# A change to a kernel

A Trainium2 kernel in raw Bass. Each change is traced through the code before it is run; then its result is given, and at the end why.

## The inputs

From the reference program:

~~~python
D_MODEL = 1024
BATCH = 1
SEQ = 128
DEPTH = 2
DEC_BATCH = 1
DEC_SEQ = 256
PAST_LEN = 128
GRID_W = 64
HEAD_DIM = 64
N_HEADS_NA = 8
WIN_ROWS = 8
WIN_COLS = 16
N_HEADS_SWA = 4
N_KV_SWA = 2
SWA_RADIUS = 128
SWA_BLOCK = 128
N_HEADS_RET = 4
RET_CHUNK = 128
CTX_Q_BLOCK = 128
WIDTH_NA = N_HEADS_NA * HEAD_DIM
WIDTH_SWA = N_HEADS_SWA * HEAD_DIM
WIDTH_KV_SWA = N_KV_SWA * HEAD_DIM
WIDTH_RET = N_HEADS_RET * HEAD_DIM
IN_SPLITS = (WIDTH_NA, WIDTH_NA, WIDTH_NA, WIDTH_SWA, WIDTH_KV_SWA, WIDTH_KV_SWA,
             WIDTH_RET, WIDTH_RET, WIDTH_RET, WIDTH_RET, D_MODEL, D_MODEL, D_MODEL)
IN_COLS = sum(IN_SPLITS)
N_GROUPS = 4
EXPERTS_PER_GROUP = 4
N_EXPERTS = N_GROUPS * EXPERTS_PER_GROUP
TOP_K_EXPERT = 2
D_EXPERT = D_MODEL // 4
ROPE_BASE = 10000.0
EPS = 1e-6
kernel_name = "hybrid_dit_natten_swa_retention_hmoe_step"
F32 = jnp.float32
~~~

The reference program's inputs, by name, type and shape:

~~~text
x_prompt: float32 [1, 128, 1024]
x_sample: float32 [1, 256, 1024]
c: float32 [1, 1024]
cache_na_k: float32 [1, 2, 8, 128, 64]
cache_na_v: float32 [1, 2, 8, 128, 64]
cache_swa_k: float32 [1, 2, 2, 128, 64]
cache_swa_v: float32 [1, 2, 2, 128, 64]
state_ret: float32 [1, 2, 2, 4, 64, 64]
c_ctx: float32 [1024]
ada_w: float32 [2, 1024, 6144]
ada_b: float32 [2, 6144]
norm1_g: float32 [2, 1024]
norm2_g: float32 [2, 1024]
w_in: float32 [2, 1024, 6144]
na_rpb: float32 [2, 8, 15, 31]
swa_sink: float32 [2, 4]
ret_decay: float32 [2, 2, 4]
ret_norm_g: float32 [2, 256]
w_br_na: float32 [2, 512, 1024]
w_br_swa: float32 [2, 256, 1024]
w_br_ret: float32 [2, 256, 1024]
w_out: float32 [2, 1024, 1024]
router_group_w: float32 [2, 1024, 4]
router_group_b: float32 [2, 4]
router_expert_w: float32 [2, 1024, 16]
router_expert_b: float32 [2, 16]
w_gate: float32 [2, 16, 1024, 256]
w_up: float32 [2, 16, 1024, 256]
w_down: float32 [2, 16, 256, 1024]
final_norm_g: float32 [1024]
~~~

## The kernel

This version passes the check below. Parts that the changes do not touch are left out, as marked.

~~~python
from contextlib import ExitStack
import numpy as np
import concourse.bass as bass
from concourse import mybir
F32 = mybir.dt.float32
F32R = mybir.dt.float32r
U32 = mybir.dt.uint32
I32 = mybir.dt.int32
ALU = mybir.AluOpType
ACT = mybir.ActivationFunctionType
AX_X = mybir.AxisListType.X
P = 128
D = 1024
DEPTH = 2
TILES = 3
TOK = TILES * P
KT = D // P
GRID_W = 64
HD = 64
# ... lines 20 to 24 left out
N_EXP, N_GRP, D_EXP = 16, 4, 256
IN_COLS = 6144
EPS = 1e-6
NEG = -1e30
CAP = 96
EXTRA = 7
ALL_BLOCKS = N_EXP + EXTRA
BLOCKS = -(-ALL_BLOCKS * CAP // P)
QA, KA, VA, QS, KS, VS, QR, KR, VR, GR = 0, 512, 1024, 1536, 1792, 1920, 2048, 2304, 2560, 2816
Z_COLS = 3072
CH = 256
SLOTS = 4
Z_CHUNKS = Z_COLS // CH
# ... lines 38 to 62 left out
EXPERT_SLOTS = SLOTS + 4
# ... lines 64 to 85 left out
C_IDENT, C_COS, C_SIN = 0, 128, 192
# ... lines 87 to 91 left out
C_BEFORE = 1108
C_ONE = 1236
C_BLOCK = 1237
C_GROUP = 1253
# ... lines 96 to 98 left out
C_END = 1412
# ... lines 100 to 140 left out
def build(nc, a, out):
    ctx = ExitStack()
    with ctx:
        def sb(name, shape, dtype=F32):
            return ctx.enter_context(nc.sbuf_tensor(name, shape, dtype))
        def sem(name):
            return ctx.enter_context(nc.semaphore(name))
        x = sb("x", [P, TILES, D])
        h_hi = sb("h_hi", [P, KT, TOK], F32R)
# ... lines 150 to 152 left out
        arena = sb("arena", [P, 60 * 256])
        hT = arena[:, 0:KT * TOK].rearrange("p (k n) -> p k n", k=KT)
        zt = arena[:, 0:TILES * Z_COLS].rearrange("p (t c) -> p t c", t=TILES)
        def gate_tile(f):
            if f < 3:
                at = (1, 2, 0)[f] * Z_COLS + KA
            elif f < 18:
                at = 9216 + (0, 1, 4, 5, 2, 3, 6, 7, 8, 9, 10, 11, 12, 13, 14)[f - 3] * TOK
            elif f < 21:
                at = (f - 18) * Z_COLS + KA + TOK
            else:
                at = (f - 21) * Z_COLS + KR
# ... lines 165 to 168 left out
        ret_g = arena[:, 14976:15232]
        bias_turned = arena[:, 11904:11904 + HEADS_NA * 384].rearrange("p (h c) -> p h c", c=384)
        xg = arena[0:CAP, 0:4096].rearrange("p (b c) -> p b c", b=4)
        yb = arena[0:CAP, 4096:8192].rearrange("p (b c) -> p b c", b=4)
# ... lines 173 to 179 stand in the diff
        r16 = arena[:, 4328:4520].rearrange("p (n t e) -> p n t e", n=4, t=TILES)
        lo = arena[:, 4520:4580].rearrange("p (t c) -> p t c", t=TILES)
        rmod = arena[:, 4608:4656].rearrange("p (t e) -> p t e", e=16)
        hot_rmod = arena[:, 4656:4752].rearrange("p (k t e) -> p k t e", k=2, e=16)
        lane = arena[:, 4752:4758].rearrange("p (k t) -> p k t", k=2)
# ... lines 185 to 191 stand in the diff
        yg = arena[:, 0:6144].rearrange("p (k t c) -> p k t c", k=2, t=TILES)
        ring = sb("ring", [P, SLOTS, KT, CH])
        def slot_tile(slot):
# ... lines 195 to 197 left out
            at = arena[:, 10496 + 2048 * n:10496 + 2048 * (n + 1)] if n < 2 else biasT[:, 2048 * (n - 2):2048 * (n - 1)]
# ... lines 199 to 207 left out
        xn = work[:, 0:3072].rearrange("p (t c) -> p t c", t=TILES)
# ... lines 209 to 219 left out
        cst = sb("cst", [P, C_END])
# ... lines 221 to 233 left out
        shift = sb("shift", [P, 2, KT, 2])
        scale = sb("scale", [P, 2, KT, 2])
        ssq = sb("ssq", [P, 2 * TILES])
        msq = sb("msq", [P, TILES])
        rstd = sb("rstd", [P, TILES])
        ssq12 = sb("ssq12", [P, 12])
        msq12 = sb("msq12", [P, 12])
        rstd12 = sb("rstd12", [P, 12])
        mhalf = sb("mhalf", [P, 12])
        zero1 = sb("zero1", [P, 1])
        rw = sb("rw", [P, KT, 20])
        rb = sb("rb", [P, 20])
# ... lines 246 to 266 left out
        token_i = ctx.enter_context(nc.sbuf_tensor("token_i", [P, ALL_BLOCKS], U32))
        extra_i = ctx.enter_context(nc.sbuf_tensor("extra_i", [1, EXTRA + 2], I32))
        fing = biasT[:, 0:D]
        ps = ctx.enter_context(nc.psum_tensor("ps", [P, 8, 512], F32))
        ident = cst[:, C_IDENT:C_IDENT + P]
# ... lines 272 to 289 left out
        mod_ready = sem("mod_ready")
        gb_psum, GB = sem("gb_psum"), 8
        gb_ready = sem("gb_ready")
        x_ready, XR = sem("x_ready"), 6
        out_tile = sem("out_tile")
        x_half = sem("x_half")
# ... lines 296 to 305 stand in the diff
        whi_ready, wlo_ready = sem("whi_ready"), sem("wlo_ready")
# ... lines 307 to 342 left out
        ret_ssq = sem("ret_ssq")
        rsq_ready = sem("rsq_ready")
# ... lines 345 to 352 left out
        zT_part = sem("zT_part")
# ... lines 354 to 360 stand in the diff
        hot_ready = sem("hot_ready")
        rank_psum = sem("rank_psum")
# ... lines 363 to 367 left out
        tokens_ready = sem("tokens_ready")
# ... lines 369 to 400 left out
        SCALED = (0, 1, 2, 3, 8, 9, 13, 14)
# ... lines 402 to 408 left out
        MODS = [(0, 0), (0, 1), (0, 3), (0, 4), (1, 0), (1, 1), (1, 3), (1, 4)]
# ... lines 410 to 415 stand in the diff
        def gate_weights(w, q):
            return w[:, q % 2].rearrange("p k c -> p (k c)").rearrange("p (k n) -> p k n", n=P)
        def hi_quarter(eng, l, seg, c, q):
# ... lines 419 to 422 left out
            if q == 1:
                before = (seg, l, c - 1) if c else {"z": ("out", l - 1, 3), "g": ("z", l, Z_CHUNKS - 1),
# ... lines 425 to 429 left out
            if seg in ("g", "br"):
                j, k0 = q // 2, 4 * (q % 2)
# ... lines 432 to 434 left out
        def lo_quarter(eng, l, seg, c, q):
            n = SPLIT[seg] + c
            eng.wait_ge(whi_ready, l * QUARTERS + (4 * n + q + 1))
            if seg in ("g", "br"):
                j, k0 = q // 2, 4 * (q % 2)
# ... lines 440 to 519 left out
        def _(pe):
# ... lines 521 to 548 left out
            def broadcast_attn_gate(l, n):
                pe.wait_ge(ada_row, ADA_ROW[l, 2] + 1)
                if n:
                    pe.wait_ge(gb_ready, l * GB + n)
                at = row_of(l, 2) + n % 2 * 512
                pe.matmul(ps[:, 7, :], cst[:, C_GROUP + n // 2:C_GROUP + n // 2 + 1].to_broadcast([P, P]),
                          mrow[:, at:at + 512], start=True, stop=True).then_inc(gb_psum, 1)
# ... lines 556 to 572 stand in the diff
            pe.wait_ge(cst_loaded, 16)
            pe.wait_ge(gains_loaded, 16 * 4 * DEPTH)
            pe.transpose(ps[:, 7, 0:96], gain_rows, cst[0:96, C_IDENT:C_IDENT + 96]).then_inc(cols_psum, 1)
            ada_chunk(0, 1, 0)
            ada_chunk(0, 1, 1)
# ... lines 578 to 591 stand in the diff
                        pe.wait_ge(small_loaded, l * SMALL_L + SMALL_L)
                        pe.wait_ge(mod_ready, MODS.index((l, 3)) + 1)
                    for n, bank in enumerate(BIAS_BANK):
# ... lines 595 to 841 left out
                for s in range(4):
                    for q in range(4):
# ... lines 844 to 847 left out
                        for t in range(TILES):
                            for n, (zx, wx) in enumerate(((h_hi, w_hi), (h_hi, w_lo), (h_lo, w_hi))):
                                mm = pe.matmul(ps[:, 3 * (s // 2) + t, :], zx[:, k, t * P:(t + 1) * P],
                                               wx[:, q % 2].rearrange("p k c -> p (k c)"),
                                               start=(k == 0 and n == 0), stop=(k == KT - 1 and n == 2))
# ... lines 853 to 893 stand in the diff
                                          cst[0:CAP, C_IDENT:C_IDENT + CAP])
# ... lines 895 to 964 left out
        def _(dve):
            count = [0]
            def link(ins):
                count[0] += 1
                ins.then_inc(dve_chain, 1)
            def linked():
                dve.wait_ge(dve_chain, count[0])
            def bcast(ap, shape, axis):
                return ap.unsqueeze(axis).to_broadcast(shape)
# ... lines 974 to 1011 left out
            for l in range(DEPTH):
                def done(item):
                    dve.wait_ge(chunk_done, SEQ[item] + 1)
                def ada_rows(ll, sec, half):
                    done(("ada", ll, sec, 2 * half + 1))
                    at = row_of(ll, sec) + half * 512
                    dve.tensor_copy(mrow[:, at:at + 512], ps[:, ada_bank(ll, sec, half), :]).then_inc(ada_row, 1)
                def attn_gate_rows(n):
                    dve.wait_ge(adab_loaded, l * 64 + 32)
                    dve.wait_ge(gb_psum, l * GB + n + 1 + 1)
                    row = gb[:, n // 2, n % 2 * 512:(n % 2 + 1) * 512]
                    dve.tensor_tensor(row, row, ps[:, 7, :], ALU.add).then_inc(gb_ready, 1)
                def moe_gate_rows():
                    dve.wait_ge(adab_loaded, l * 64 + 64)
# ... lines 1026 to 1032 stand in the diff
                def modulation(ll, sec):
                    m = MODS.index((ll, sec))
                    dve.wait_ge(mod_psum, m + 1)
                    v = ps[:, 7, 0:256].rearrange("p (b j r) -> p j b r", b=2, r=32)[:, :, :, 0:2]
                    which = sec // 3
                    bias = bcast(modb[:, ll, sec - sec // 3, :].rearrange("p (j b) -> p j b", b=2), [P, 4, 2, 2], 3)
                    if sec % 3 == 0:
                        dve.tensor_tensor(shift[:, which].rearrange("p (j b) c -> p j b c", b=2), v, bias, ALU.add).then_inc(mod_ready, 1)
                        return
                    link(dve.tensor_tensor(scale[:, which].rearrange("p (j b) c -> p j b c", b=2), v, bias, ALU.add))
                    linked()
                    dve.scalar_tensor_tensor(out=scale[:, which], in0=scale[:, which], scalar=1.0,
# ... lines 1045 to 1052 stand in the diff
                        mod_row_copy(0, 0)
                        modulation(0, 0)
                        ada_rows(0, 1, 1)
                        mod_row_copy(0, 1)
                        modulation(0, 1)
                    if which == 0:
# ... lines 1059 to 1071 stand in the diff
                    dve.wait_ge(split_hi, l * 4 + r + 1)
                    dve.tensor_tensor(h_lo[:, 2 * r:2 * r + 2, :], hT[:, 2 * r:2 * r + 2, :],
                                      h_hi[:, 2 * r:2 * r + 2, :].bitcast(F32), ALU.subtract).then_inc(split_lo, 1)
# ... lines 1075 to 1088 left out
                def rotated():
                    dve.wait_ge(zt_act, l * ZD + 3)
                    for n, (odd, tab) in enumerate(((0, C_COS), (1, C_SIN), (0, C_SIN), (1, C_COS))):
                        src = zt[:, 1:3, QS + odd:QS + 384:2].rearrange("p t (h i) -> p t h i", i=32)
# ... lines 1093 to 1340 left out
                def x_update(s):
# ... lines 1342 to 1345 left out
                    at = s % 2 * CH
# ... lines 1347 to 1353 left out
                def x_tile(t):
# ... lines 1355 to 1360 left out
                    dve.wait_ge(out_read, l * 5 + 2 + t + 1)
                    dve.scalar_tensor_tensor(out=x[:, t, 512:D], in0=tmp, scalar=0.5, in1=x[:, t, 512:D],
                                             op0=ALU.mult, op1=ALU.add).then_inc(x_ready, 1)
                for s in range(4):
                    for q in range(4):
                        if s or q >= 2:
                            lo_quarter(dve, l, "out", s, q)
                        if s == 2 and q % 2 == 1:
# ... lines 1369 to 1375 stand in the diff
                iota4 = cst[:, C_IOTA:C_IOTA + 4]
                def one_hot(values, n, iota, maximum, tmp, idx, out_hot):
                    link(dve.tensor_reduce(maximum, values, AX_X, ALU.max))
# ... lines 1379 to 1384 left out
                    link(dve.tensor_reduce(idx, tmp, AX_X, ALU.min))
# ... lines 1386 to 1396 stand in the diff
                dve.tensor_tensor(r4[:, 2], g, bcast(r1[:, 0, :], [P, TILES, 4], 2), ALU.subtract).then_inc(router_sub, 1)
                e4 = lo[:, :, 4:20].rearrange("p t (g e) -> p t g e", e=4)
                em = r16[:, 0]
# ... lines 1400 to 1403 left out
                link(dve.tensor_tensor(em.rearrange("p t (g e) -> p t g e", e=4), em.rearrange("p t (g e) -> p t g e", e=4),
                                       bcast(r4[:, 0], [P, TILES, 4, 4], 3), ALU.add))
                linked()
                one_hot(em, 16, iota16, r1[:, 2, :], r16[:, 1], r1[:, 1, :], r16[:, 2])
# ... lines 1408 to 1414 stand in the diff
                linked()
# ... lines 1416 to 1420 left out
                link(dve.reciprocal(r1[:, 6, :], r1[:, 5, :]))
# ... lines 1422 to 1467 stand in the diff
                link(dve.tensor_tensor(first, slot_f[:, :, :], lane, ALU.subtract))
                linked()
                tokens6 = [P, 2 * TILES, ALL_BLOCKS]
                link(dve.tensor_tensor(at_block[:, :, 1], bcast(cst[:, C_BLOCKS:C_BLOCKS + ALL_BLOCKS], tokens6, 1),
                                       bcast(first.rearrange("p k t -> p (k t)"), tokens6, 2), ALU.is_equal))
                dve.tensor_tensor(at_lane.rearrange("p k t n -> p (k t) n"), bcast(cst[:, C_LANE:C_LANE + CAP], [P, 2 * TILES, CAP], 1),
                                  bcast(lane.rearrange("p k t -> p (k t)"), [P, 2 * TILES, CAP], 2), ALU.is_equal).then_inc(places_ready, 1)
# ... lines 1475 to 1487 left out
                link(dve.tensor_copy(extra_i[0:1, 0:1], ends[0:1, 15:16]))
                link(dve.tensor_copy(extra_i[0:1, 1:1 + EXTRA], ownerf[0:1, :]))
# ... lines 1490 to 1498 stand in the diff
                linked()
                def block_gate(b):
                    return dve.scalar_tensor_tensor(out=slot_gate[:, b % 2], in0=gb[0:CAP, 0, :], scalar=slot_ctx[:, b:b + 1],
# ... lines 1502 to 1575 left out
                for t in range(TILES):
                    dve.wait_ge(yg_loaded[t], l * 32 + 32)
                    link(dve.tensor_tensor(yg[:, 0, t], yg[:, 0, t], yg[:, 1, t], ALU.add))
# ... lines 1579 to 1587 stand in the diff
        def _(act):
            act.dma_start(x[:, 0, :], a["x_prompt"][0]).then_inc(x_loaded, 16)
            act.dma_start(x[:, 1:3, :], a["x_sample"][0].rearrange("(t p) d -> p t d", p=P)).then_inc(x_loaded, 16)
            for ll in range(DEPTH):
                at = 48 * ll
                for n, name in enumerate(("norm1_g", "norm2_g")):
                    act.dma_start(gain_rows[at + 8 * n:at + 8 * n + 8, :], a[name][ll].rearrange("(k p) -> k p", p=P)).then_inc(gains_loaded, 16)
# ... lines 1595 to 1607 left out
            def decay(step):
# ... lines 1609 to 1611 left out
                for h in range(h0, h0 + 2):
                    n = ll * 8 + h
                    act.activation(dec[:, ll, h, :], once[:, 256:384], ACT.Exp,
                                   scale=lg[:, n:n + 1]).then_inc(act_init, 1)
                    act.activation(back[:, ll * 4 + h, :], once[:, 384:512], ACT.Exp,
                                   scale=lg[:, n + 4:n + 5]).then_inc(act_init, 1)
            act.wait_ge(x_loaded, 32)
            def squares(ready, by_tile=False):
                for t in range(TILES):
                    act.wait_ge(x_ready, ready - (TILES - 1 - t if by_tile else 0))
# ... lines 1622 to 1644 stand in the diff
                for c in range(Z_CHUNKS):
# ... lines 1646 to 1741 left out
                for t in range(TILES):
                    squares_of_half(0, t).then_inc(ssq_step, 1)
                for t in range(TILES):
                    act.wait_ge(x_ready, l * XR + 2 + t)
                    squares_of_half(1, t).then_inc(ssq_ready, 1)
                norm(1)
# ... lines 1748 to 1754 stand in the diff
                act.activation(r1[:, 4, :], r1[:, 4, :], ACT.Exp).then_inc(router_exp, 1)
                def inputs_copied(e):
# ... lines 1757 to 1759 left out
                    act.activation(hgT[:, e % 2, 0:4, :].rearrange("p k n -> p (k n)"), ps[:, 0, 0:4 * CAP],
                                   ACT.Copy).then_inc(hg_act, 1)
# ... lines 1762 to 1797 left out
                with act.If(extra > 0):
                    act.wait_ge(y_stored[0], l * Y_STORES[0] + Y_STORES[0])
                    with act.Fori(0, EXTRA) as n:
                        row = act.snap(n * CAP + N_EXP * CAP)
                        act.wait_ge(ov_g, l * EXTRA + n + 1)
                        act.activation(act_t[:, 0], ps[:, 2, 0:2 * CAP], ACT.Tanh, scale=0.5).then_inc(ov_t, 1)
                        act.wait_ge(ov_ye, l * EXTRA + n + 1)
                        act.dma_start(a["ys"][bass.ds(row, CAP)], yb[:, 0, :]).then_inc(ov_ys, 16)
# ... lines 1806 to 1808 left out
                    act.sem_inc(ov_ys, 16 * EXTRA)
# ... lines 1810 to 1820 stand in the diff
                loads = [
                    (rw[:, :, 0:4], a["router_group_w"][row].rearrange("a (k p) c -> p (a k) c", p=P)),
                    (rw[:, :, 4:20], a["router_expert_w"][row].rearrange("a (k p) c -> p (a k) c", p=P)),
# ... lines 1824 to 1839 left out
                for rp in range(2):
                    for h in range(HEADS_NA):
# ... lines 1842 to 1844 left out
                        src = bass.AP(tensor=a["na_rpb_flat"].tensor, offset=off,
                                      ap=[[1, GRID_W], [RPB_W, 6], [1, GRID_W]])
                        pool.dma_start(bias_turned[rp * GRID_W:(rp + 1) * GRID_W, h, :].rearrange("p (s c) -> p s c", s=6),
                                     src).then_inc(small_loaded, 16)
            for l in range(DEPTH):
                def gate_bias(section):
                    for c in range(2):
                        pool.dma_start(gb[:, c, :], a["ada_b"][bass.ds(l, 1), section * D:(section + 1) * D].to_broadcast([P, D])
                                       ).then_inc(adab_loaded, 16)
# ... lines 1854 to 1860 stand in the diff
                pool.wait_ge(init_dve, 14)
# ... lines 1862 to 1871 left out
                if l == 0:
                    fill = BLOCKS - N_EXP * CAP // P
                    pool.dma_start(a["ys"][N_EXP * CAP:BLOCKS * P].rearrange("(b p) d -> p b d", p=P),
                                   x[:, 0:1, :].to_broadcast([P, fill, D])).then_inc(filled, 16)
# ... lines 1876 to 1889 stand in the diff
                pool.wait_ge(filled, 16)
                pool.wait_ge(tokens_ready, l + 1)
                pool.wait_ge(xs_stored, l * 16 + 16)
                def load_block(b):
                    pool.indirect_dma_start(xg[:, b % 4, :], None, a["xs"],
                                            bass.IndirectOffsetOnAxis(ap=token_i[0:CAP, b:b + 1], axis=0)).then_inc(xg_loaded[b % 4], 16)
# ... lines 1896 to 1924 left out
                for t in range(TILES):
                    for k in range(2):
# ... lines 1927 to 1933 stand in the diff
            pool.dma_start(out["y_sample"][0].rearrange("(t p) d -> p t d", p=P), xn[:, 1:3, :]).then_inc(stored, 16)
            pool.wait_ge(kv_stored, DEPTH * KV_L)
            pool.wait_ge(state_stored, DEPTH * 16)
# ... lines 1937 to 1952 left out
    for name, shape in _OUTS.items():
# ... lines 1954 to 1959 left out
~~~

## The check

Each version is built for the chip and then run in the instruction-level simulator with its race detector on. The run must end, and the outputs must be finite and agree with the reference within bounds. A version can fail by a data race, a semaphore race, a deadlock, NaN or inf, wrong values, a read of memory that it has not written, or a refusal by the build. The simulator fills memory that was never written with NaN and refuses most reads of bytes that still belong to an earlier tile. The race detector takes semaphore waits and drains, with what follows from them, as order. Queue order serves between TensorE's matmuls and transposes, except in the row-tile case below; on another engine it does not order a compute instruction's write after an earlier compute instruction's read, whatever the distance. It also counts as data races, when nothing orders them, two engines on one PSUM bank and 32-partition quadrant, reads included; two matmuls from different row tiles of one tiling mode into one bank and quadrant; and two Pool instructions in which different Q7 cores both read or both write the same 16 partitions, the cores being counted from each operand's start partition. A wait on an engine's compute instruction covers its earlier compute instructions. Most reads of SBUF or PSUM bytes last written under another tensor's name are refused, padding included.

## Change 1, to the kernel above

~~~diff
--- before.py
+++ after.py
@@ -173,7 +173,7 @@
         hgT = arena[:, 8192:8192+16*CAP].rearrange("p (b k n) -> p b k n", b=2, k=KT)
         act_t = arena[:, 9728:9728+4*CAP].rearrange("p (b c) -> p b c", b=2)
         aT = arena[:, 10112:10112+4*CAP].rearrange("p (b c) -> p b c", b=2)
-        hotsum = arena[:, 4096:4144].rearrange("p (t e) -> p t e", e=16)
+        hotsum = arena[:, 6144:6144 + 144].rearrange("p (t e) -> p t e", e=16)
         e16 = arena[:, 4144:4208].rearrange("p (n e) -> p n e", e=16)
         owner = arena[:, 4208:4208 + 16 * EXTRA].rearrange("p (n e) -> p n e", e=16)
         ownerf = arena[:, 4320:4320 + EXTRA]
@@ -185,7 +185,6 @@
         first = arena[:, 4758:4764].rearrange("p (k t) -> p k t", k=2)
         at_lane = arena[:, 4768:4768 + 6 * CAP].rearrange("p (k t n) -> p k t n", k=2, t=TILES)
         at_block = arena[:, 5536:5536 + 12 * ALL_BLOCKS].rearrange("p (kt v n) -> p kt v n", v=2, n=ALL_BLOCKS)
-        loT = arena[0:20, 6144:6144 + TOK]
         slot_w = arena[0:CAP, 14656:14656 + ALL_BLOCKS]
         slot_ctx = arena[0:CAP, 14688:14688 + ALL_BLOCKS]
         spare = arena[0:1, 14592:14592 + 4 * EXTRA]
@@ -296,10 +295,9 @@
         ssq_ready, SSQ = sem("ssq_ready"), 6
         ssq_step = sem("ssq_step")
         pool_step = sem("pool_step")
-        POOL_L = 3
-        rstd_ready, RS = sem("rstd_ready"), 2
+        rstd_ready, RS = sem("rstd_ready"), 4
         xn_ready, XN = sem("xn_ready"), 6
-        xT_psum, XT = sem("xT_psum"), 16
+        xT_psum, XT = sem("xT_psum"), 32
         hT_dve, HT = sem("hT_dve"), 16
         hT_act = sem("hT_act")
         split_hi, split_lo = sem("split_hi"), sem("split_lo")
@@ -354,7 +352,6 @@
         zT_ready = sem("zT_ready")
         z_hi, z_lo = sem("z_hi"), sem("z_lo")
         out_read = sem("out_read")
-        loT_psum, loT_ready = sem("loT_psum"), sem("loT_ready")
         lo_psum = sem("lo_psum")
         h2_psum = sem("h2_psum")
         h2_ready = sem("h2_ready")
@@ -410,6 +407,27 @@
         MROW = {0: 0, 1: 0, 2: 0, 3: 1, 4: 0, 5: 1}
         def ada_bank(l, sec, half):
             return 5 + half if l == 0 and sec < 2 else 6
+        def turned(l, which, k, c):
+            if (l, which) == (0, 0):
+                return 2 * k + c + 1
+            return l * XT + 16 * which + KT * c + (k | (1 if c else 3)) + 1
+        def normed(l, which, k, c):
+            if (l, which) == (0, 0):
+                return (hT_act if k % 2 else hT_dve), 2 * (k // 2) + c + 1
+            if c == 0:
+                return (hT_act if k // 4 else hT_dve), l * HT + 8 * which + k % 4 + 1
+            return (hT_act if k // 2 % 2 else hT_dve), l * HT + 8 * which + 4 + 2 * (k // 4) + k % 2 + 1
+        def tile_turned(k, t):
+            if t == 0:
+                return ps[:, k // 4, (k % 4) * P:(k % 4 + 1) * P]
+            at = k % 2 * 256 + (t - 1) * P
+            return ps[:, 2 + k // 2, at:at + P]
+        def part_turned(l, which, k, c):
+            if (l, which) == (0, 0):
+                return ps[:, k, P * c:(P, TOK)[c]]
+            if c == 0:
+                return tile_turned(k, 0)
+            return ps[:, 2 + k // 2, k % 2 * 256:k % 2 * 256 + 256]
         def row_of(l, sec):
             return D if (l, sec) == (0, 1) else D * MROW[sec]
         SPLIT = {"z": 0, "g": Z_CHUNKS, "br": Z_CHUNKS + G_CHUNKS, "out": Z_CHUNKS + G_CHUNKS + 4}
@@ -556,17 +574,28 @@
             def broadcast_moe_gate(l):
                 for cnd in range(2):
                     for half in range(2):
-                        pe.matmul(ps[:, 4 + 2 * cnd + half, :], cst[:, C_GROUP + cnd:C_GROUP + cnd + 1].to_broadcast([P, P]),
+                        pe.matmul(ps[:, 2 * cnd + half, :], cst[:, C_GROUP + cnd:C_GROUP + cnd + 1].to_broadcast([P, P]),
                                   mrow[:, row_of(l, 5) + half * 512:row_of(l, 5) + (half + 1) * 512],
                                   start=True, stop=True).then_inc(gb_psum, 1)
-            def norm_transposes(l, which, k0, k1):
-                pe.wait_ge(xn_ready, l * XN + 3 * which + 3)
+            def first_transposes(k0, k1):
+                pe.wait_ge(xn_ready, 3)
                 for k in range(k0, k1):
                     if k == KT - 1:
-                        pe.wait_ge(mod_ready, MODS.index((l, 3 * which + 1)) + 1)
+                        pe.wait_ge(mod_ready, MODS.index((0, 1)) + 1)
                     for t in range(TILES):
                         mm = pe.transpose(ps[:, k, t * P:(t + 1) * P], xn[:, t, k * P:(k + 1) * P], ident)
-                    mm.then_inc(xT_psum, 1)
+                        if t != 1:
+                            mm.then_inc(xT_psum, 1)
+            def norm_transposes(l, which):
+                pe.wait_ge(mod_ready, MODS.index((l, 3 * which + 1)) + 1)
+                for t in range(TILES):
+                    pe.wait_ge(xn_ready, l * XN + 3 * which + t + 1)
+                    if which:
+                        pe.wait_ge(out_read, l * 5 + (5 if t else 2))
+                    for k in range(KT):
+                        mm = pe.transpose(tile_turned(k, t), xn[:, t, k * P:(k + 1) * P], ident)
+                        if t != 1:
+                            mm.then_inc(xT_psum, 1)
             pe.wait_ge(init_dve, 3)
             for c in range(4):
                 ada_chunk(0, 0, c)
@@ -578,14 +607,17 @@
             pe.wait_ge(cols_ready, 1)
             pe.wait_ge(group_ready, 1)
             mod_sums(0, 0)
-            norm_transposes(0, 0, 0, 5)
+            first_transposes(0, 5)
             ada_chunk(0, 1, 2)
             mod_columns(0, 0)
             ada_chunk(0, 1, 3)
             mod_sums(0, 1)
             mod_columns(0, 1)
             for l in range(DEPTH):
-                norm_transposes(l, 0, 0 if l else 5, KT)
+                if l:
+                    norm_transposes(l, 0)
+                else:
+                    first_transposes(5, KT)
                 def bias_rows_turned(part):
                     if part == 0:
                         pe.wait_ge(zt_dve, l * ZD + ZD + 1)
@@ -853,41 +885,36 @@
                             if s == 3 and q == 3 and t < TILES - 1:
                                 mm.then_inc(out_tile, 1)
                         mm.then_inc(quarter_done if q < 3 else chunk_done, 1)
-                pe.wait_ge(out_read, l * 5 + 5)
-                norm_transposes(l, 1, 0, KT)
+                norm_transposes(l, 1)
+                pe.wait_ge(*normed(l, 1, 3, 0))
+                pe.wait_ge(*normed(l, 1, 7, 0))
                 for k in range(KT):
-                    pe.wait_ge(hT_act if k % 2 else hT_dve, l * HT + 8 + 2 * (k // 2 + 1))
-                    mm = pe.matmul(ps[0:20, 0, 0:TOK], rw[:, k, :], hT[:, k, :], start=(k == 0), stop=(k == KT - 1))
-                mm.then_inc(loT_psum, 1)
+                    pe.matmul(ps[:, 6, 0:20], hT[:, k, 0:P], rw[:, k, :], start=(k == 0), stop=(k == KT - 1))
+                for k in range(KT):
+                    pe.wait_ge(*normed(l, 1, k, 1))
+                    for t in (1, 2):
+                        mm = pe.matmul(ps[:, 5 + t, 20:40], hT[:, k, t * P:(t + 1) * P], rw[:, k, :],
+                                       start=(k == 0), stop=(k == KT - 1))
+                mm.then_inc(lo_psum, 1)
                 for t in range(TILES):
                     for k in range(KT):
-                        mm = pe.transpose(ps[:, 2 + 2 * t + k // 4, (k % 4) * P:(k % 4 + 1) * P], hT[:, k, t * P:(t + 1) * P], ident)
+                        mm = pe.transpose(ps[:, 2 * t + k // 4, (k % 4) * P:(k % 4 + 1) * P], hT[:, k, t * P:(t + 1) * P], ident)
                     mm.then_inc(h2_psum, 1)
-                    if t == 0:
-                        pe.wait_ge(loT_ready, l + 1)
-                        for tt in range(TILES):
-                            mm = pe.transpose(ps[:, 1, tt * 20:(tt + 1) * 20], loT[:, tt * P:(tt + 1) * P],
-                                              cst[0:20, C_IDENT:C_IDENT + 20])
-                        mm.then_inc(lo_psum, 1)
                 ones = cst[:, C_ONE:C_ONE + 1].to_broadcast([P, P])
-                pe.wait_ge(hot_ready, l * 1 + 1)
-                for t in range(TILES):
-                    for before in range(t):
-                        pe.matmul(ps[:, 0, 64 + 16 * t:80 + 16 * t], ones, hotsum[:, before, :], start=(before == 0), stop=False)
-                    pe.matmul(ps[:, 0, 64 + 16 * t:80 + 16 * t], cst[:, C_BEFORE:C_BEFORE + P], hotsum[:, t, :],
-                              start=(t == 0), stop=True)
-                for t in range(TILES):
-                    mm = pe.matmul(ps[:, 0, 112:128], ones, hotsum[:, t, :], start=(t == 0), stop=(t == TILES - 1))
-                mm.then_inc(rank_psum, 1)
+                pe.wait_ge(hot_ready, l * 2 + 1)
+                pe.matmul(ps[:, 6, 64:128], cst[:, C_BEFORE:C_BEFORE + P], hotsum[:, 0:4, :].rearrange("p t e -> p (t e)"),
+                          start=True, stop=False)
+                pe.wait_ge(hot_ready, l * 2 + 2)
+                pe.matmul(ps[:, 6, 80:128], ones, hotsum[:, 0:9:4, :], start=False, stop=True).then_inc(rank_psum, 1)
                 pe.wait_ge(h2_ready, l * TILES + TILES)
+                broadcast_moe_gate(l)
                 pe.wait_ge(places_ready, l * 2 + 2)
                 for k in range(2):
                     for t in range(TILES):
-                        mm = pe.matmul(ps[0:CAP, 0, 128:128 + 2 * ALL_BLOCKS], at_lane[:, k, t, :],
+                        mm = pe.matmul(ps[0:CAP, 6, 128:128 + 2 * ALL_BLOCKS], at_lane[:, k, t, :],
                                        at_block[:, k * TILES + t].rearrange("p v n -> p (v n)"),
                                        start=(k == 0 and t == 0), stop=(k == 1 and t == TILES - 1))
                 mm.then_inc(token_psum, 1)
-                broadcast_moe_gate(l)
                 def expert_inputs(src):
                     for k in range(KT):
                         mm = pe.transpose(ps[:, k // 4, (k % 4) * CAP:(k % 4 + 1) * CAP], src[:, k * P:(k + 1) * P],
@@ -1026,7 +1053,7 @@
                     for n in range(4):
                         dve.wait_ge(gb_psum, l * GB + 4 + n + 1 + 1)
                         row = gb[:, n // 2, (n % 2) * 512:(n % 2 + 1) * 512]
-                        dve.tensor_tensor(row, row, ps[:, 4 + n, :], ALU.add).then_inc(gb_ready, 1)
+                        dve.tensor_tensor(row, row, ps[:, n, :], ALU.add).then_inc(gb_ready, 1)
                 def mod_row_copy(ll, sec):
                     dve.wait_ge(mod_sum, MODS.index((ll, sec)) + 1)
                     dve.tensor_copy(mod_rows, ps[:, 7, 0:256]).then_inc(mod_rows_ready, 1)
@@ -1045,8 +1072,8 @@
                                              in1=bcast(gain[:, ll, which, :], [P, KT, 2], 2),
                                              op0=ALU.add, op1=ALU.mult).then_inc(mod_ready, 1)
                 def norm(which):
-                    dve.wait_ge(rstd_ready, l * RS + which + 1)
                     for t in range(TILES):
+                        dve.wait_ge(rstd_ready, l * RS + 2 * which + (2 if t == TILES - 1 else 1))
                         dve.tensor_scalar(xn[:, t, :], x[:, t, :], rstd[:, t:t + 1], None, ALU.mult).then_inc(xn_ready, 1)
                     if l == 0 and which == 0:
                         ada_rows(0, 1, 0)
@@ -1059,13 +1086,25 @@
                         for q in range(2):
                             lo_quarter(dve, l, "z", 0, q)
                     dve.wait_ge(mod_ready, MODS.index((l, 3 * which + 1)) + 1)
-                    for k in range(0, KT, 2):
-                        dve.wait_ge(xT_psum, l * XT + 8 * which + k + 1)
-                        for c, (n0, n1) in enumerate(((0, P), (P, TOK))):
-                            dve.tensor_scalar(hT[:, k, n0:n1], ps[:, k, n0:n1], scale[:, which, k, c:c + 1], shift[:, which, k, c:c + 1],
-                                              ALU.mult, ALU.add).then_inc(hT_dve, 1)
-                        if which == 0 and k:
-                            low_part(k // 2 - 1)
+                    def piece(k, c):
+                        n0, n1 = ((0, P), (P, TOK))[c]
+                        dve.wait_ge(xT_psum, turned(l, which, k, c))
+                        dve.tensor_scalar(hT[:, k, n0:n1], part_turned(l, which, k, c), scale[:, which, k, c:c + 1], shift[:, which, k, c:c + 1],
+                                          ALU.mult, ALU.add).then_inc(hT_dve, 1)
+                    if l or which:
+                        for k in range(4):
+                            piece(k, 0)
+                        for k in (0, 1, 4, 5):
+                            piece(k, 1)
+                        if which == 0:
+                            for r in range(3):
+                                low_part(r)
+                    else:
+                        for k in range(0, KT, 2):
+                            piece(k, 0)
+                            piece(k, 1)
+                            if k:
+                                low_part(k // 2 - 1)
                     if which == 0:
                         low_part(3)
                 def low_part(r):
@@ -1369,7 +1408,6 @@
                             x_update(q // 2)
                 for t in range(TILES):
                     x_tile(t)
-                dve.wait_ge(x_ready, l * XR + 4)
                 dve.wait_ge(x_half, l * 2 + 2)
                 norm(1)
                 iota16 = cst[:, C_IOTA:C_IOTA + 16]
@@ -1386,11 +1424,11 @@
                     linked()
                     link(dve.tensor_tensor(out_hot, tmp, bcast(idx, [P, TILES, n], 2), ALU.is_equal))
                     linked()
-                dve.wait_ge(loT_psum, l + 1)
-                dve.tensor_copy(loT, ps[0:20, 0, 0:TOK]).then_inc(loT_ready, 1)
+                link(dve.memset(hotsum[:, 3, :], 0.0))
                 dve.wait_ge(lo_psum, l * 1 + 1)
-                link(dve.tensor_tensor(lo[:, :, :], ps[:, 1, 0:60].rearrange("p (t c) -> p t c", t=TILES),
-                                       bcast(rb[:, :], [P, TILES, 20], 1), ALU.add))
+                link(dve.tensor_tensor(lo[:, 0:2, :], ps[:, 6, 0:40].rearrange("p (t c) -> p t c", t=2),
+                                       bcast(rb[:, :], [P, 2, 20], 1), ALU.add))
+                link(dve.tensor_tensor(lo[:, 2, :], ps[:, 7, 20:40], rb[:, :], ALU.add))
                 linked()
                 g = lo[:, :, 0:4]
                 one_hot(g, 4, iota4, r1[:, 0, :], r4[:, 0], r1[:, 1, :], r4[:, 1])
@@ -1408,7 +1446,11 @@
                 link(dve.scalar_tensor_tensor(out=em, in0=r16[:, 2], scalar=2 * NEG, in1=em, op0=ALU.mult, op1=ALU.add))
                 linked()
                 one_hot(em, 16, iota16, r1[:, 3, :], r16[:, 1], r1[:, 1, :], r16[:, 3])
-                dve.tensor_tensor(hotsum[:, :, :], r16[:, 2], r16[:, 3], ALU.add).then_inc(hot_ready, 1)
+                dve.tensor_tensor(hotsum[:, 0:TILES, :], r16[:, 2], r16[:, 3], ALU.add).then_inc(hot_ready, 1)
+                dve.wait_ge(hot_ready, l * 2 + 1)
+                link(dve.tensor_tensor(hotsum[:, 4, :], hotsum[:, 0, :], hotsum[:, 1, :], ALU.add))
+                linked()
+                dve.tensor_tensor(hotsum[:, 8, :], hotsum[:, 4, :], hotsum[:, 2, :], ALU.add).then_inc(hot_ready, 1)
                 dve.tensor_tensor(r1[:, 4, :], r1[:, 3, :], r1[:, 2, :], ALU.subtract).then_inc(router_sub, 1)
                 dve.wait_ge(router_exp, l * 2 + 1)
                 link(dve.tensor_reduce(r1[:, 5, :], r4[:, 2], AX_X, ALU.add))
@@ -1422,46 +1464,43 @@
                 linked()
                 link(dve.tensor_tensor(r1[:, 7, :], r1[:, 6, :], r1[:, 4, :], ALU.mult))
                 dve.wait_ge(rank_psum, l * 1 + 1)
-                rank = ps[:, 0, 64:112].rearrange("p (t e) -> p t e", t=TILES)
-                counts = ps[:, 0, 112:128]
+                rank = ps[:, 6, 64:112].rearrange("p (t e) -> p t e", t=TILES)
+                counts = ps[:, 6, 112:128]
+                hots = r16[:, 2:4]
                 link(dve.tensor_scalar(e16[:, 0, :], counts, CAP + 0.5, None, ALU.is_gt))
+                link(dve.tensor_scalar(rmod, rank, CAP - 0.5, None, ALU.is_gt))
                 for n in (2, 3):
                     linked()
                     link(dve.scalar_tensor_tensor(out=e16[:, 0, :], in0=counts, scalar=n * CAP + 0.5, in1=e16[:, 0, :],
                                                   op0=ALU.is_gt, op1=ALU.add))
-                linked()
-                link(dve.tensor_copy(e16[:, 1, :], e16[:, 0, :]))
+                    link(dve.scalar_tensor_tensor(out=rmod, in0=rank, scalar=n * CAP - 0.5, in1=rmod, op0=ALU.is_gt, op1=ALU.add))
                 for n, shift_by in enumerate((1, 2, 4, 8)):
                     linked()
-                    src, dst = e16[:, 1 + n % 2, :], e16[:, 2 - n % 2, :]
+                    src, dst = e16[:, (0, 2, 1, 2)[n], :], e16[:, 2 - n % 2, :]
                     link(dve.tensor_tensor(dst[:, shift_by:16], src[:, shift_by:16], src[:, 0:16 - shift_by], ALU.add))
                     link(dve.tensor_copy(dst[:, 0:shift_by], src[:, 0:shift_by]))
+                    if n == 0:
+                        link(dve.scalar_tensor_tensor(out=rmod, in0=rmod, scalar=-float(CAP), in1=rank, op0=ALU.mult, op1=ALU.add))
+                    if n == 1:
+                        link(dve.tensor_tensor(hot_rmod, hots, bcast(rmod, [P, 2, TILES, 16], 1), ALU.mult))
+                    if n == 2:
+                        link(dve.tensor_reduce(lane, hot_rmod, AX_X, ALU.add))
+                    if n == 3:
+                        link(dve.tensor_tensor(r16[:, 0], rank, bcast(cst[:, C_BLOCK:C_BLOCK + 16], [P, TILES, 16], 1), ALU.add))
                 linked()
                 ends = e16[:, 1, :]
-                link(dve.tensor_tensor(e16[:, 3, :], ends, e16[:, 0, :], ALU.subtract))
-                linked()
-                link(dve.tensor_scalar(e16[:, 3, :], e16[:, 3, :], float(N_EXP - 1), float(CAP), ALU.add, ALU.mult))
-                linked()
-                link(dve.tensor_tensor(e16[:, 3, :], e16[:, 3, :], cst[:, C_BLOCK:C_BLOCK + 16], ALU.subtract))
-                link(dve.tensor_tensor(r16[:, 0], rank, bcast(cst[:, C_BLOCK:C_BLOCK + 16], [P, TILES, 16], 1), ALU.add))
+                link(dve.scalar_tensor_tensor(out=e16[:, 3, :], in0=ends, scalar=float(N_EXP - 1), in1=e16[:, 0, :],
+                                              op0=ALU.add, op1=ALU.subtract))
+                linked()
+                link(dve.scalar_tensor_tensor(out=e16[:, 3, :], in0=e16[:, 3, :], scalar=float(CAP), in1=cst[:, C_BLOCK:C_BLOCK + 16],
+                                              op0=ALU.mult, op1=ALU.subtract))
                 linked()
                 link(dve.scalar_tensor_tensor(out=r16[:, 1], in0=rank, scalar=CAP - 0.5, in1=bcast(e16[:, 3, :], [P, TILES, 16], 1),
                                               op0=ALU.is_gt, op1=ALU.mult))
                 linked()
                 link(dve.tensor_tensor(r16[:, 0], r16[:, 0], r16[:, 1], ALU.add))
                 linked()
-                link(dve.tensor_scalar(rmod, rank, CAP - 0.5, None, ALU.is_gt))
-                for n in (2, 3):
-                    linked()
-                    link(dve.scalar_tensor_tensor(out=rmod, in0=rank, scalar=n * CAP - 0.5, in1=rmod, op0=ALU.is_gt, op1=ALU.add))
-                linked()
-                link(dve.scalar_tensor_tensor(out=rmod, in0=rmod, scalar=-float(CAP), in1=rank, op0=ALU.mult, op1=ALU.add))
-                linked()
-                hots = r16[:, 2:4]
-                link(dve.tensor_tensor(hot_rmod, hots, bcast(rmod, [P, 2, TILES, 16], 1), ALU.mult))
-                linked()
                 link(dve.tensor_tensor(hots, hots, bcast(r16[:, 0], [P, 2, TILES, 16], 1), ALU.mult))
-                link(dve.tensor_reduce(lane, hot_rmod, AX_X, ALU.add))
                 linked()
                 link(dve.tensor_reduce(slot_f[:, :, :], hots, AX_X, ALU.add))
                 linked()
@@ -1490,9 +1529,9 @@
                 linked()
                 dve.tensor_copy(extra_i[0:1, 1 + EXTRA:2 + EXTRA], ends[0:1, 15:16]).then_inc(routed, 1)
                 dve.wait_ge(token_psum, l + 1)
-                dve.tensor_copy(token_i[0:CAP, :], ps[0:CAP, 0, 128:128 + ALL_BLOCKS]).then_inc(tokens_ready, 1)
-                link(dve.tensor_copy(slot_w, ps[0:CAP, 0, 128 + ALL_BLOCKS:128 + 2 * ALL_BLOCKS]))
-                link(dve.tensor_scalar(slot_ctx, ps[0:CAP, 0, 128:128 + ALL_BLOCKS], P - 0.5, None, ALU.is_lt))
+                dve.tensor_copy(token_i[0:CAP, :], ps[0:CAP, 6, 128:128 + ALL_BLOCKS]).then_inc(tokens_ready, 1)
+                link(dve.tensor_copy(slot_w, ps[0:CAP, 6, 128 + ALL_BLOCKS:128 + 2 * ALL_BLOCKS]))
+                link(dve.tensor_scalar(slot_ctx, ps[0:CAP, 6, 128:128 + ALL_BLOCKS], P - 0.5, None, ALU.is_lt))
                 moe_gate_rows()
                 dve.wait_ge(gb_ready, l * GB + GB)
                 link(dve.tensor_tensor(gb[:, 0, :], gb[:, 0, :], gb[:, 1, :], ALU.subtract))
@@ -1579,9 +1618,9 @@
                     linked()
                     dve.tensor_tensor(x[:, t, :], x[:, t, :], yg[:, 0, t], ALU.add).then_inc(x_ready, 1)
                 dve.wait_ge(x_ready, l * XR + XR + 1)
-            dve.wait_ge(rstd_ready, DEPTH * RS + 1)
             dve.wait_ge(stored, 16)
             for t in range(TILES):
+                dve.wait_ge(rstd_ready, DEPTH * RS + (2 if t == TILES - 1 else 1))
                 dve.scalar_tensor_tensor(out=xn[:, t, :], in0=x[:, t, :], scalar=rstd[:, t:t + 1], in1=fing,
                                          op0=ALU.mult, op1=ALU.mult).then_inc(fin_ready, 1)
         @block.scalar
@@ -1622,23 +1661,38 @@
                     act.activation(xn[:, t, :], x[:, t, :], ACT.Square, accum_out=ssq[:, t:t + 1]).then_inc(ssq_ready, 1)
             def squares_of_half(half, t):
                 at = slice(half * 512, (half + 1) * 512)
-                return act.activation(xn[:, t, at], x[:, t, at], ACT.Square, accum_out=ssq[:, half * TILES + t:half * TILES + t + 1])
+                return act.activation(xn[:, t, at], x[:, t, at], ACT.Square, scale=D ** -0.5, accum_out=ssq[:, half * TILES + t:half * TILES + t + 1])
             for l in range(DEPTH):
                 def done(item):
                     act.wait_ge(chunk_done, SEQ[item] + 1)
                 squares(l * XR + 1, l > 0)
                 def norm(which):
                     act.wait_ge(mod_ready, MODS.index((l, 3 * which + 1)) + 1)
-                    for k in range(1, KT, 2):
-                        act.wait_ge(xT_psum, l * XT + 8 * which + k + 1)
-                        for c, (n0, n1) in enumerate(((0, P), (P, TOK))):
-                            act.activation(hT[:, k, n0:n1], ps[:, k, n0:n1], ACT.Identity, scale=scale[:, which, k, c:c + 1],
-                                           bias=shift[:, which, k, c:c + 1]).then_inc(hT_act, 1)
+                    def piece(k, c):
+                        n0, n1 = ((0, P), (P, TOK))[c]
+                        act.wait_ge(xT_psum, turned(l, which, k, c))
+                        act.activation(hT[:, k, n0:n1], part_turned(l, which, k, c), ACT.Identity, scale=scale[:, which, k, c:c + 1],
+                                       bias=shift[:, which, k, c:c + 1]).then_inc(hT_act, 1)
+                    def high_part(r):
+                        act.wait_ge(*normed(l, 0, 2 * r, 1))
+                        act.wait_ge(*normed(l, 0, 2 * r + 1, 1))
+                        act.activation(h_hi[:, 2 * r:2 * r + 2, :], hT[:, 2 * r:2 * r + 2, :], ACT.Copy).then_inc(split_hi, 1)
+                    if l or which:
+                        for k in range(4, KT):
+                            piece(k, 0)
+                        for half in range(2):
+                            for k in (4 * half + 2, 4 * half + 3):
+                                piece(k, 1)
+                            if which == 0:
+                                high_part(half)
                         if which == 0:
-                            r = k // 2
-                            act.wait_ge(hT_dve, l * HT + 2 * r + 2)
-                            act.wait_ge(hT_act, l * HT + 2 * r + 2)
-                            act.activation(h_hi[:, 2 * r:2 * r + 2, :], hT[:, 2 * r:2 * r + 2, :], ACT.Copy).then_inc(split_hi, 1)
+                            high_part(2)
+                            high_part(3)
+                    else:
+                        for k in range(1, KT, 2):
+                            piece(k, 0)
+                            piece(k, 1)
+                            high_part(k // 2)
                 for q in range(2):
                     hi_quarter(act, l, "z", 0, q)
                 norm(0)
@@ -1748,7 +1802,7 @@
                 for t in range(TILES):
                     act.wait_ge(h2_psum, l * TILES + t + 1)
                     act.activation(xn[:, t, :].rearrange("p (k h q) -> p k h q", k=KT, h=2),
-                                   ps[:, 2 + 2 * t:4 + 2 * t, :].rearrange("p h (q k) -> p k h q", k=KT), ACT.Copy).then_inc(h2_ready, 1)
+                                   ps[:, 2 * t:2 * t + 2, :].rearrange("p h (q k) -> p k h q", k=KT), ACT.Copy).then_inc(h2_ready, 1)
                 act.wait_ge(router_sub, l * 2 + 1)
                 act.activation(r4[:, 2], r4[:, 2], ACT.Exp).then_inc(router_exp, 1)
                 act.wait_ge(router_sub, l * 2 + 2)
@@ -1810,11 +1864,18 @@
             squares(DEPTH * XR + 1, True)
         @block.gpsimd
         def _(pool):
-            def root(n, ready, src, mid, dst, width, mean, signal):
+            steps = [0]
+            def step(ins):
+                steps[0] += 1
+                ins.then_inc(pool_step, 1)
+                pool.wait_ge(pool_step, steps[0])
+            def root(ready, src, mid, dst, mean, signal):
                 pool.wait_ge(*ready)
-                pool.tensor_scalar(mid[:, :], src[:, 0:width], 1.0 / mean, EPS, ALU.mult, ALU.add).then_inc(pool_step, 1)
-                pool.wait_ge(pool_step, n)
-                pool.tensor_tensor(dst[:, :], mid[:, :], mhalf[:, 0:width], ALU.pow).then_inc(signal, 1)
+                step(pool.tensor_scalar(mid, src, 1.0 / mean, EPS, ALU.mult, ALU.add))
+                pool.tensor_tensor(dst, mid, mhalf[:, 0:dst.shape[-1]], ALU.pow).then_inc(signal, 1)
+            def norm_roots(ready):
+                for t0, t1 in ((0, TILES - 1), (TILES - 1, TILES)):
+                    root((ssq_ready, ready + t1), ssq[:, t0:t1], msq[:, t0:t1], rstd[:, t0:t1], D, rstd_ready)
             pool.wait_ge(init_dve, 1)
             def small(l):
                 row = bass.ds(l, 1)
@@ -1854,7 +1915,7 @@
                 pool.wait_ge(x_ready, l * XR + 1)
                 pool.memset(biasT[:, 0:HEADS_NA * BIAS_W].rearrange("p (h c) -> p h c", c=BIAS_W)[:, :, 0:P], 0.0).then_inc(bias_ready, 1)
                 pool.memset(biasT[:, HEADS_NA * BIAS_W:], 0.0).then_inc(bias_ready, 1)
-                root(l * POOL_L + 1, (ssq_ready, l * SSQ + 3), ssq, msq, rstd, 3, D, rstd_ready)
+                norm_roots(l * SSQ)
                 pool.wait_ge(chunk_done, SEQ["z", l, 1] + 1)
                 gate_bias(2)
                 small(l)
@@ -1876,14 +1937,16 @@
                 pool.wait_ge(state_ready, l * 10 + 2)
                 pool.dma_start(out["new_state"][0][bass.ds(l, 1)].rearrange("a r h d e -> (a r h d) e").rearrange("(n p) e -> p n e", p=P),
                                state_out[:, :, :, :].rearrange("p r b e -> p (r b) e")).then_inc(state_stored, 16)
-                root(l * POOL_L + 2, (ret_ssq, l * 1 + 1), ssq12, msq12, rstd12, 12, HD, rsq_ready)
+                root((ret_ssq, l * 1 + 1), ssq12[:, :], msq12[:, :], rstd12[:, :], HD, rsq_ready)
                 for j in range(KT):
                     pool.wait_ge(zT_part, l * 8 + j + 1)
                     pool.tensor_tensor(zT[:, j, :], zT[:, j, :], br_w[:, j % 2], ALU.add).then_inc(zT_ready, 1)
-                pool.wait_ge(ssq_step, l * 2 * TILES + TILES)
-                pool.wait_ge(ssq_ready, l * SSQ + 6)
-                pool.tensor_tensor(ssq[:, 0:TILES], ssq[:, 0:TILES], ssq[:, TILES:2 * TILES], ALU.add).then_inc(ssq_step, TILES)
-                root(l * POOL_L + 3, (ssq_step, l * 2 * TILES + 2 * TILES), ssq, msq, rstd, 3, D, rstd_ready)
+                pool.wait_ge(ssq_step, l * TILES + TILES)
+                step(pool.tensor_scalar(ssq[:, 0:TILES], ssq[:, 0:TILES], 1.0, EPS, ALU.mult, ALU.add))
+                for t0, t1 in ((0, TILES - 1), (TILES - 1, TILES)):
+                    pool.wait_ge(ssq_ready, l * SSQ + TILES + t1)
+                    step(pool.tensor_tensor(msq[:, t0:t1], ssq[:, t0:t1], ssq[:, TILES + t0:TILES + t1], ALU.add))
+                    pool.tensor_tensor(rstd[:, t0:t1], msq[:, t0:t1], mhalf[:, 0:t1 - t0], ALU.pow).then_inc(rstd_ready, 1)
                 gate_bias(5)
                 pool.wait_ge(h2_ready, l * TILES + TILES)
                 pool.dma_start(a["xs"].rearrange("(t p) d -> p t d", p=P), xn).then_inc(xs_stored, 16)
@@ -1927,7 +1990,7 @@
                         pool.indirect_dma_start(yg[:, k, t], None, a["ys"],
                                                 bass.IndirectOffsetOnAxis(ap=slot_i[:, k, t:t + 1], axis=0)).then_inc(yg_loaded[t], 16)
             pool.dma_start(fing, a["final_norm_g"].unsqueeze(0).to_broadcast([P, D])).then_inc(stored, 16)
-            root(DEPTH * POOL_L + 1, (ssq_ready, DEPTH * SSQ + 3), ssq, msq, rstd, 3, D, rstd_ready)
+            norm_roots(DEPTH * SSQ)
             pool.wait_ge(fin_ready, 1)
             pool.dma_start(out["y_prompt"][0], xn[:, 0, :]).then_inc(stored, 16)
             pool.wait_ge(fin_ready, 3)
~~~

### Trace

1. Hunks in order.
- `hotsum` moves to arena 6144:6288 and grows to 9 slices; `loT` goes.
- `RS` 2→4, `XT` 16→32, `POOL_L` and the loT semaphores go.
- Helpers `turned`, `normed`, `tile_turned` and `part_turned` are added.
- PE: the moe gate broadcast uses banks 0-3. `first_transposes` serves layer 0's first norm, `norm_transposes` goes tile by tile over banks 0-5.
- PE: the router matmul writes logits to banks 6 and 7, h2 transposes use banks 0-5, ranks and tokens use bank 6, and `hot_ready` counts 2 per layer.
- DVE: gate rows read banks 0-3. `norm` waits per tile and works in `piece`s. Rank arithmetic is reordered, and the last norm waits per tile.
- ACT: `scale=D ** -0.5` in the half squares, `piece` and `high_part`, h2 reads shifted by two banks.
- Pool: `step`, `root`, `norm_roots`, and the second norm's sums are split in two.

2. `hotsum` bytes. The old `loT` began at 6144 and `at_block` ends at 5536+276 = 5812, so nothing printed beside it overlaps 6144:6288. It lies inside `zt` tile 2's QA columns and inside `yb`, both used in other phases. Slice 3 is memset under `link`, and `linked()` follows before `hot_ready` rises. Slices 0-2 come with the first `hot_ready`, slices 4 and 8 with the second. DVE waits for `hot_ready, l * 2 + 1` before reading slices 0 and 1, and for slice 4 with `linked()`. All written before read.

3. Rank sums. The first matmul writes `ps[:, 6, 64:128]` from slices 0-3, with start=True. The second, start=False, adds `ones` times slices 0, 4, 8 into 80:128: tile 1 gets hot0, tile 2 gets hot0+hot1, counts get the total on top of zero. The bits for 80:128 were set by the first matmul. The values equal the old ones.

4. Logits. Tile 0 fills bank 6, columns 0:20, to the end of its group before tile 1 opens 20:40 in the same bank. By the Trainium skill's PSUM page a starting matmul clears bits and leaves data, so tile 0's finished sums stay. Tile 2 is alone in bank 7. `lo_psum` rises on the last matmul, and DVE reads 0:40 of bank 6 and 20:40 of bank 7. The h2 transposes that follow reach `2 * t + k // 4`, at most bank 5, so they miss DVE's read.

5. Counts in the general norm. Per `which`, PE increments 8 times at t=0 and 8 at t=2, which is 16, and 32 per layer. For k=0, c=0, `turned` gives offset 4, when bank 0 is complete. For k=5, c=1 it gives 8+5+1 = 14, when k=4 and 5 in bank 4 have t=1 and t=2. For k=7, c=1 it gives 16. DVE reads banks 0, 2, 4 and ACT banks 1, 3, 5: no shared bank. `normed` for k=6, c=1 gives 4+2+0+1 = 7 on ACT, which is that piece's seventh increment. HT stays 16. This path is sound.

6. Counts in layer 0's first norm. `first_transposes` runs, for each k,
`pe.transpose(ps[:, k, t * P:(t + 1) * P], ...)` and `if t != 1: mm.then_inc(xT_psum, 1)`.
For k=5: t=0 brings the semaphore to 11, t=1 adds nothing, t=2 brings 12. The reader waits `turned(0, 0, 5, 0)` = 2*5+0+1 = 11. Is anything left to write in bank 5 at 11? Yes: t=1 writes 128:256 and t=2 writes 256:384 of the same bank, on all quadrants, while ACT's `piece(5, 0)` reads `ps[:, 5, 0:128]`. Columns are disjoint, but bank and quadrants are shared. The PSUM page of the Trainium skill states that a TensorE write against a ScalarE or VectorE read on one bank and quadrant collides even at disjoint columns.

7. Could another wait order them? For k=0 to 4 it can: both readers first wait `mod_ready` for (0, 1), which DVE raises after `mod_psum` from `mod_columns(0, 1)`, issued after `first_transposes(0, 5)`. A wait on that later PE instruction covers the earlier ones. For k=5, 6 and 7 the transposes are issued after `mod_columns(0, 1)`. ACT before `piece(5, 0)` has waited for xT_psum up to turned(3, 1) = 8 and, in `high_part(1)`, for DVE's piece (2, 1), itself behind 6. Neither covers k=5's t=1 or t=2. PE between t=0 and t=2 has no wait at all. For k=6, DVE waits 13 and reads bank 6 while t=1 and t=2 of k=6 are unordered; `low_part` waits only on `split_hi`. For k=7, ACT waits 15, with the same gap; PE's `mod_ready` wait comes before t=0 and does not order t=1 and t=2 against ACT's read. The old loop incremented once, after t=2, so a reader always had the whole bank. The suspicion stands: three unordered bank overlaps.

8. Gate banks. `broadcast_moe_gate` now writes banks 0-3 after `h2_ready` reaches l*3+3, so ACT's h2 reads are done. DVE reads these banks in `moe_gate_rows`, after `tokens_ready`. `expert_inputs` also writes banks from 0, `ps[:, k // 4, ...]`. Whether a wait on `gb_ready` precedes its first call lies in lines left out, so no finding rests here.

9. Pool sums. Halves are scaled by 1/D; `ssq * 1.0 + EPS` runs after `ssq_step` l*3+3. Then `ssq_ready` l*6+5 admits tiles 0-1 and l*6+6 tile 2. `msq` steps are waited through `pool_step`. `rstd_ready` rises 2 per norm, 4 per layer, matching `2 * which + 1` and `+ 2`. The removed `x_ready, l * XR + 4` wait is replaced by the chain x_ready → ACT square → ssq_ready → Pool → rstd_ready, tile 2 under the second increment.

10. Rank arithmetic. Sources (0, 2, 1, 2) and destinations (2, 1, 2, 1) end in e16 slice 1, as `ends` expects. `rmod` is complete before n=0, `hot_rmod` at n=1 precedes the overwriting of `hots`, and `lane` follows at n=2 after `linked()`. Each op has at most one PSUM tensor input. Sound.

11. Weighing. The arithmetic and general norm hold, and no wait appears that cannot be met. The fault of steps 6 and 7 lies in layer 0's first norm, ahead of every other place examined, and lacks an ordering edge on every schedule. Forecast: the race detector reports a PSUM bank conflict, first between PE's transposes into bank 5 (or 6, 7) and the c=0 read.

Verdict before the run: it fails with a data race (chance of passing: 8 in 100).

### Result

The version failed with a data race.

~~~text
PsumBankConflict: PSUM bank conflict (core 0): Activation READ(ps) and the earlier PE WRITE(ps) both use PSUM bank 5, partitions 0-31, and nothing orders them: the earlier instruction is PE instruction #95 and engine Activation is only synchronized with PE instructions through #93.
Prior Instruction I-899 :  PE Matmult out=[dt.float32@ps_set+2816:[[4096, 128], [1, 128]]] in=[dt.float32@cst_set:[[1412, 128], [1, 128]], dt.float32@work_set+2688:[[3840, 128], [1, 128]]] start_tensor_calc=True stop_tensor_calc=True is_transpose=True tile_size=(128, 128) tile_position=(0, 0)  update:S[xT_psum]++1
Current Instruction I-10890 : ACT Activation wait:S[xT_psum]>=11 out=[dt.float32@arena_set+1920:[[15360, 128], [1, 128]]] in=[dt.float32@ps_set+2560:[[4096, 128], [1, 128]], dt.float32@shift_set+10:[[32, 128], [1, 1]], dt.float32@scale_set+10:[[32, 128], [1, 1]], 0] func=ActivationFunctionType.Identity  update:S[hT_act]++1
~~~

## Trying a fix

Steps 6 and 7 found it. ACT's `piece(5, 0)` waits for 11, which covers PE through #93, tile 0's transpose; #95, tile 2's, still writes bank 5 at 2816. `turned` must count to 2 * k + 2 for both pieces, which also mends k=6 and 7.

~~~diff
--- before.py
+++ after.py
@@ -410,5 +410,5 @@
         def turned(l, which, k, c):
             if (l, which) == (0, 0):
-                return 2 * k + c + 1
+                return 2 * k + 2
             return l * XT + 16 * which + KT * c + (k | (1 if c else 3)) + 1
         def normed(l, which, k, c):
~~~

At 2 * k + 2 tile 2's transpose of that k has finished, so bank k has no writer left when either piece reads it; k=5 waits for 12. The total stays 16 and DVE raises `mod_ready` before its pieces, so no deadlock arises. The remaining risk is a second fault hidden behind this one, chiefly the moe gate rows in banks 0-3 against `expert_inputs`, whose waits are likely in left-out lines. Chance of passing: 82 in 100.

The patched version passed the check.

The passed check confirms that no reported race is left in layer 0's first norm and that no second fault which the check catches was hidden behind it; the patched version was not run on a chip. The patch cures the fault. It gives up starting a c=0 piece before t=1 and t=2 of its own bank, an overlap that was legal at no k. For k=6 and 7 no run showed a conflict separately. The forecast's doubt about `expert_inputs` guessed at left-out lines.

## Why change 1 failed

The deciding rule is in the check's text and the Trainium skill's PSUM page: two engines on one bank and quadrant, with nothing to order them, conflict even at disjoint columns. That page reports `PSUM_COLLISION` and wrong data for colliding reads on trn2, so on a chip the read can return wrong data when the two overlap. This kernel itself was not run there. Before the change, the single increment after t=2 of each k protected these reads: every count stood for a whole bank.

The trace in hindsight. The trace's forecast was right, and by the real cause: step 6 found the count and step 7 excluded the other ordering edges. Step 10 has a false phrase, "`rmod` is complete before n=0". Only the threshold count is finished there; the fold with `scalar=-float(CAP)` is issued at n == 0, and the `linked()` opening n=1 orders it before `hot_rmod`, so its conclusion holds. Step 8 left open what stands in left-out lines about `expert_inputs`. The patched version keeps the gate banks, `hotsum`, the shared logits bank and the split root sums and passed, so those doubts settle for the simulator.

To carry over. When a per-bank signal is split into earlier partial signals, check that the reader's waits, taken together, cover every TensorE write in that bank and quadrant that is not itself ordered after the read, not just the writes to the columns it reads. Check each bank separately, since an unrelated wait may cover only some of them.
